# A change to a kernel

A Trainium2 kernel in Tile for eight cores. Each change is traced through the code before it is run; then its result is given, and at the end why.

## The inputs

From the reference program:

~~~python
D_MODEL = 1024
BATCH = 1
SEQ = 1024
DEPTH = 1
DEC_BATCH = 1
DEC_SEQ = 1024
PAST_LEN = 128
MIX_W = D_MODEL
POOL_W = MIX_W // 2
N_POOL = 4
POOL_GROUP = POOL_W // N_POOL
POOL_WINDOWS = (2, 4, 8, 16)
HEAD_DIM = 64
N_HEADS = (MIX_W - POOL_W) // HEAD_DIM
N_KV = 2
GROUP = N_HEADS // N_KV
Q_W = N_HEADS * HEAD_DIM
KV_W = N_KV * HEAD_DIM
IN_W = POOL_W + Q_W + 2 * KV_W
AX_DIM = HEAD_DIM // 2
ROPE_THETA = 10000.0
GRID_W = 64
Q_BLOCK = 128
D_FF = ((8 * D_MODEL // 3 + 255) // 256) * 256
PLE_DIM = 256
EPS = 1e-6
kernel_name = "hybrid_pool_gqa_axial_encoder"
_drawn_inputs = setup_float32
def setup_float32(seed: int = 0) -> dict:
    key = jax.random.key(0)
    ks = jax.random.split(key, 24)
    f32 = jnp.float32
    def nrm(k, shape, scale):
        return jax.random.normal(k, shape, f32) * scale
    def gain(k, shape):
        return 1.0 + 0.05 * jax.random.normal(k, shape, f32)
    return {
        "x_prompt": nrm(ks[0], (BATCH, SEQ, D_MODEL), 1.0),
        "x_sample": nrm(ks[1], (DEC_BATCH, DEC_SEQ, D_MODEL), 1.0),
        "p_prompt": nrm(ks[2], (DEPTH, BATCH, SEQ, PLE_DIM), 1.0),
        "p_sample": nrm(ks[3], (DEPTH, DEC_BATCH, DEC_SEQ, PLE_DIM), 1.0),
        "ln_mix_pre": gain(ks[4], (DEPTH, D_MODEL)),
        "ln_mix_post": gain(ks[5], (DEPTH, D_MODEL)),
        "w_in": nrm(ks[6], (DEPTH, D_MODEL, IN_W), D_MODEL ** -0.5),
        "pool_w": nrm(ks[7], (DEPTH, N_POOL, POOL_GROUP, POOL_GROUP), POOL_GROUP ** -0.5),
        "pool_scale": gain(ks[8], (DEPTH, POOL_W)),
        "q_norm": gain(ks[9], (DEPTH, HEAD_DIM)),
        "k_norm": gain(ks[10], (DEPTH, HEAD_DIM)),
        "w_out": nrm(ks[11], (DEPTH, MIX_W, D_MODEL), MIX_W ** -0.5),
        "ln_ffn_pre": gain(ks[12], (DEPTH, D_MODEL)),
        "ln_ffn_post": gain(ks[13], (DEPTH, D_MODEL)),
        "w_gate": nrm(ks[14], (DEPTH, D_MODEL, D_FF), D_MODEL ** -0.5),
        "w_up": nrm(ks[15], (DEPTH, D_MODEL, D_FF), D_MODEL ** -0.5),
        "w_down": nrm(ks[16], (DEPTH, D_FF, D_MODEL), D_FF ** -0.5),
        "w_ple_proj": nrm(ks[17], (DEPTH, PLE_DIM, D_MODEL), PLE_DIM ** -0.5),
        "w_ple_gate": nrm(ks[18], (DEPTH, D_MODEL, D_MODEL), D_MODEL ** -0.5),
        "b_ple_gate": nrm(ks[19], (DEPTH, D_MODEL), 0.02),
    }
def setup_float32(seed=0):
    import zlib
    import numpy as np
    out = dict(_drawn_inputs(seed))
    spreads = {}
    factors = {'q_norm': 8.0, 'k_norm': 8.0, 'b_ple_gate': 29.053}
    for name, (base, spread) in spreads.items():
        noise = np.random.default_rng([zlib.crc32(name.encode()), seed]).standard_normal(out[name].shape)
        drawn = base * np.exp(spread * noise) if base else spread * noise
        out[name] = __import__('jax').numpy.asarray(drawn.astype(out[name].dtype))
    for name, factor in factors.items():
        out[name] = (out[name] * factor).astype(out[name].dtype)
    return out
def setup_inputs():
    return {k: jnp.asarray(v).astype(jnp.bfloat16) for k, v in setup_float32(0).items()}
~~~

## The kernel

This version passes the check below. Parts that the changes do not touch are left out, as marked.

~~~python
import contextlib
import numpy as np
import concourse.bass as bass
import concourse.tile as tile
from concourse import mybir
from concourse.libnrt import PhysicalAddress, get_dma_mask_from_physical, logical_to_physical_core_id
from concourse.libnrt import TRN2_NUM_CORES_PER_NODE as NODE
BF = mybir.dt.bfloat16
F16 = mybir.dt.float16
F32 = mybir.dt.float32
ALU = mybir.AluOpType
ACT = mybir.ActivationFunctionType
AX = mybir.AxisListType
_SHARD = ("core_a", "core_b", "hbm")
EPS = 1e-6
WINDOWS = (2, 4, 8, 16)
MSCALE = 256.0
def input_shard_spec():
    return {
        "p_prompt": (None, None, _SHARD, None),
        "p_sample": (None, None, _SHARD, None),
    }
# ... lines 23 to 46 left out
def _route(logical, node_id_4):
    phys = [logical_to_physical_core_id(lg, node_id_4, trn_type="TRN2") for lg in (logical, logical - logical % 8)]
    return phys[1], get_dma_mask_from_physical(*phys)
def routes(arm):
    lg, node = arm.logical % NODE, arm.node_id_4
    first = lg - lg % 8
    total = sum(bin(_route(first + r, node)[1]).count("1") for r in range(1, 8))
    return (*_route(lg, node), total)
SAME_ARMS = [_route(lg, 0) for lg in range(NODE)] == [_route(lg, 1) for lg in range(NODE)]
def kernel(tc, ins, outs):
# ... lines 57 to 68 left out
    ET = mybir.EngineType
    pid = nc.partition_id()
    with contextlib.ExitStack() as stack, (
# ... lines 72 to 79 left out
        def pbank(shape, dt=F32, tag="st", bufs=3):
            return ps_pool.tile(shape, dt, name="ps_" + tag, tag=tag, bufs=bufs)
        phS = stack.enter_context(contextlib.ExitStack())
        psS = phS.enter_context(tc.psum_pool(name="psS", bufs=1))
        def pbig(shape, dt=F32):
            return psS.tile(shape, dt, name="ps_s", tag="s", bufs=2)
        warm = cst.tile([128, 512], BF, name="warm")
# ... lines 87 to 91 left out
        x_sb = act.tile([128, 2, 1024], BF, name="x_sb")
        for t in range(2):
            nc.sync.dma_start(out=x_sb[:, t, :], in_=xs[t][0, bass.ds(pid * 128, 128), :])
        id16 = cst.tile([128, 128], F16, name="id16")
        nc.scalar.dma_start(out=id16[:], in_=id16_d[:, :])
        g8 = cst.tile([8, 2, 128], BF, name="g8")
        nc.scalar.dma_start(out=g8[:, 0, :], in_=ins["ln_mix_pre"][0].rearrange("(a b) -> a b", a=8))
        qkn = cst.tile([128, 2, 64], BF, name="qkn")
        nc.scalar.dma_start(out=qkn[:, 0, :], in_=ins["k_norm"][0].partition_broadcast(128))
        rope = cst.tile([128, 128], F32, name="rope")
        nc.scalar.dma_start(out=rope[:], in_=rope_d[bass.ds(pid * 128, 128), :])
        nc.scalar.dma_start(out=qkn[:, 1, :], in_=ins["q_norm"][0].partition_broadcast(128))
        xh_sb = tmp.tile([128, 1024], BF, name="xh_sb", tag="h", bufs=2)[0:32, :]
# ... lines 105 to 110 left out
        hmask = cst.tile([32, 1], F32, name="hmask")
        nc.gpsimd.dma_start(out=hmask[:], in_=mask_d[bass.ds(pid * 32, 32), :])
        def wtile(src, ncols, pool=None, bufs=None):
            pool = pool or wr
            t_ = pool.tile([128, 4096], BF, name="wr", tag="wr")
            v = t_[:, 0:src.shape[1] * ncols].rearrange("p (a n) -> p a n", n=ncols)
            d = nc.sync.dma_start(out=v, in_=src)
            return v, d
        w_in_r = w_in.rearrange("(ko p) n -> p ko n", p=128)
        wkv, _ = wtile(w_in_r[:, :, 1024:1280], 256)
        kaug = p1.tile([65, 8, 2, 2, 128], F16, name="kaug")
        icnt = p1.tile([128, 4, 128], F16, name="icnt")
        wq = wr.tile([128, 4096], BF, name="wr", tag="wr").rearrange("p (a n) -> p a n", n=512)
        for hf in range(2):
# ... lines 125 to 128 left out
        p_sb = p1.tile([128, 2, 256], BF, name="p_sb")
        for t in range(2):
            nc.sync.dma_start(out=p_sb[:, t, :], in_=ps[t][0, 0])
        wu, _ = wtile(w_in_r[:, :, 0:512], 512)
        ones = cst.tile([128, 128], F16, name="ones")
        nc.vector.memset(ones[:], 1.0)
        onesb = cst.tile([1, 128], BF, name="onesb")
        nc.vector.memset(onesb[:], 1.0)
        mhalf = cst.tile([128, 8], F32, name="mhalf")
        nc.vector.memset(mhalf[:], -0.5)
        vaug = p1.tile([128, 8, 2, 2, 65], BF, name="vaug")
        mine_v = p1.tile([128, 2, 2, 65], BF, name="mine_v")
        nc.vector.memset(mine_v[:, :, :, 64:65], 1.0)
        idb = cst.tile([128, 128], BF, name="idb")
        nc.vector.tensor_copy(idb[:], id16[:])
        def vtile():
            return tmp.tile([128, 16], F32, name="var", tag="var", bufs=4)
        def sstile():
            return tmp.tile([128, 2], F32, name="ss", tag="ss", bufs=6)
        def square(src, acc, parts=128):
            junk = tmp.tile([128, 1024], BF, name="junk", tag="junk", bufs=1)[0:parts, 0:src.free_size()]
            nc.scalar.activation(junk, src, ACT.Square, accum_out=acc)
        def power(v, parts=128, n=1):
            r = tmp.tile([128, 8], F32, name="rstd", tag="rstd", bufs=6)[0:parts, 0:n]
            nc.gpsimd.tensor_tensor(out=r, in0=v, in1=mhalf[0:parts, 0:n], op=ALU.pow)
            return r
        def mean_eps(ss, eps):
            v = vtile()
            nc.vector.tensor_scalar(out=v[:, 0:1], in0=ss[:, 0:1], scalar1=1.0 / 1024, scalar2=eps, op0=ALU.mult, op1=ALU.add)
            nc.vector.scalar_tensor_tensor(out=v[:, 1:2], in0=ss[:, 1:2], scalar=1.0 / 1024, in1=v[:, 0:1], op0=ALU.mult, op1=ALU.add)
            return v[:, 1:2]
        hT = p1.tile([128, 8, 2, 144], F16, name="hT")
        gT = cst.tile([128, 2, 8], F32, name="gT")
        def gain_T(i):
            pg8 = pbank([128, 8], BF, tag="o", bufs=1)
            nc.tensor.transpose(pg8[:], g8[:, i, :], idb[0:8, 0:8])
            nc.vector.tensor_copy(gT[:, i, :], pg8[:])
        def x_T(t):
            pt = pbank([128, 8, 128], BF)
            for k in range(8):
                nc.tensor.transpose(pt[:, k, :], x_sb[:, t, k * 128:(k + 1) * 128], idb[:])
            for hf in range(2):
                ks = slice(hf * 4, hf * 4 + 4)
                nc.vector.tensor_tensor(out=hT[:, ks, t, 8:136], in0=pt[:, ks, :], in1=gT[:, 0, ks].unsqueeze(2).to_broadcast([128, 4, 128]), op=ALU.mult)
        gain_T(0)
        ssx = sstile()
        for t in range(2):
            x_T(t)
            square(x_sb[:, t, :], ssx[:, t:t + 1])
        epsx = cst.tile([128, 2], F32, name="epsx")
        vx = vtile()[:, 0:2]
        nc.vector.tensor_scalar(out=vx, in0=ssx[:], scalar1=1.0 / 1024, scalar2=EPS, op0=ALU.mult, op1=ALU.add)
        nc.vector.tensor_scalar(out=epsx[:], in0=vx, scalar1=EPS, scalar2=None, op0=ALU.mult)
        rx = power(vx, n=2)
        def table(i, sc):
            C = cst.tile([128, 64], F32, name=f"C{i}")
            S = cst.tile([128, 64], F32, name=f"S{i}")
            gn = qkn[:, i, :]
            nc.vector.scalar_tensor_tensor(out=C[:], in0=gn, scalar=sc, in1=rope[:, 0:64], op0=ALU.mult, op1=ALU.mult)
            gp = gn.rearrange("p (i two) -> p i two", two=2)
            Sv = S[:].rearrange("p (i two) -> p i two", two=2)
            rv = rope[:, 64:128].rearrange("p (i two) -> p i two", two=2)
            for a in range(2):
                nc.vector.scalar_tensor_tensor(out=Sv[:, :, a], in0=gp[:, :, 1 - a], scalar=sc, in1=rv[:, :, a], op0=ALU.mult, op1=ALU.mult)
            return C, S
        def rope_square(src, na, nb):
            n = na * nb
            sq = tmp.tile([128, 512], F32, name="sq", tag="t2k", bufs=5)
            nc.scalar.activation(sq[:, 0:n * 64].rearrange("p (a b d) -> p a b d", a=na, d=64), src, ACT.Square)
            return sq
        def rope_norm(src, sq, na, nb, tab, eps_ap, out, eng):
            C, S = tab
# ... lines 201 to 203 left out
            V = nc.vector
            def v4(t_):
                return t_[:, 0:n * 64].rearrange("p (a b d) -> p a b d", a=na, d=64)
            def h4(ap, a):
                return ap.rearrange("p a b (i two) -> p a b i two", two=2)[:, :, :, :, a]
            ss = tmp.tile([128, 16], F32, name="ssh", tag="ssh", bufs=3)
            t1 = tmp.tile([128, 512], F32, name="t1", tag="t2k", bufs=5)
            t2 = tmp.tile([128, 512], F32, name="t2", tag="t2k", bufs=5)
            def bc(ap, shape):
                return ap.unsqueeze(1).unsqueeze(1).to_broadcast(shape)
# ... lines 214 to 226 left out
        mine_k = p1.tile([128, 2, 128], F16, name="mine_k")
        mine_ka = p1.tile([64, 2, 2, 128], F16, name="mine_ka")
        every = p1.tile([128, 8, 2, 128], F16, name="every")
# ... lines 230 to 233 left out
        kro = tmp.tile([128, 2, 2, 64], F16, name="kro", tag="kro", bufs=1)
# ... lines 235 to 239 left out
        qT = p1.tile([128, 2, 4, 128], F16, name="qT")
        qaug = p1.tile([65, 2, 2, 2, 2, 128], F16, name="qaug")
        pqs = [None, None]
        def q_proj(t, k0, k1):
            if k0 == 0:
                pqs[t] = pbig([128, 2, 512])
            for k in range(k0, k1):
                nc.tensor.matmul(pqs[t][:, 0, :], lhsT=hT[:, k, t, 8:136], rhs=wq[:, k, :], start=(k == 0), stop=(k == 7))
        def q_view(t):
            return pqs[t][:, 0, :].rearrange("p (a h d) -> p a h d", a=1, d=64)
        def q_norm(t, sq, eng):
            qro = tmp.tile([128, 4, 2, 64], F16, name="qro", tag="qro", bufs=2)
            rope_norm(q_view(t), sq, 1, 8, tab_q, epsx[:, t:t + 1], qro[:].rearrange("p j g d -> p g j d"), eng)
            return qro
        def rope_norm_pool(src, sq):
            G = nc.gpsimd
            C, S = tab_q
            S2 = S[:].rearrange("p (i two) -> p i two", two=2)
            qro = tmp.tile([128, 4, 2, 64], F16, name="qro", tag="qro", bufs=2)
            t1 = tmp.tile([128, 512], F32, name="t1", tag="t2k", bufs=5)
            t2 = tmp.tile([128, 512], F32, name="t2", tag="t2k", bufs=5)
            def v3(t_):
                return t_[:].rearrange("p (h d) -> p h d", d=64)
            def h3(t_, a):
                return t_[:].rearrange("p (h i two) -> p h i two", two=2, i=32)[:, :, :, a]
            G.tensor_tensor(out=v3(t1), in0=v3(src), in1=C[:].unsqueeze(1).to_broadcast([128, 8, 64]), op=ALU.mult)
            for a in range(2):
                G.tensor_tensor(out=h3(t2, a), in0=h3(src, 1 - a), in1=S2[:, :, a].unsqueeze(1).to_broadcast([128, 8, 32]), op=ALU.mult)
            G.tensor_tensor(out=t1[:], in0=t1[:], in1=t2[:], op=ALU.add)
            ss = tmp.tile([128, 16], F32, name="ssh", tag="ssh", bufs=3)
            nc.vector.tensor_reduce(out=ss[:, 0:8], in_=v3(sq), axis=AX.X, op=ALU.add)
            v = vtile()
            nc.vector.tensor_scalar(out=v[:, 0:8], in0=ss[:, 0:8], scalar1=1.0 / 64, scalar2=epsx[:, 1:2], op0=ALU.mult, op1=ALU.add)
            y = power(v[:, 0:8], n=8)
            G.tensor_tensor(out=qro[:].rearrange("p j g d -> p g j d"), in0=t1[:].rearrange("p (g j d) -> p g j d", g=2, d=64),
                            in1=y.rearrange("p (g j) -> p g j", g=2).unsqueeze(3).to_broadcast([128, 2, 4, 64]), op=ALU.mult)
            return qro
        def q_transpose(t, qro):
            pqt = pbank([128, 4, 128], F16)
            for j in range(4):
                nc.tensor.transpose(pqt[:, j, :], qro[:, j, :, :].rearrange("p g d -> p (g d)"), id16[:])
            nc.scalar.copy(qT[:, t, :, :], pqt[:])
        def q_aug(t):
            for g in range(2):
                nc.vector.tensor_copy(qaug[0:64, t, :, g, :, :], qT[g * 64:(g + 1) * 64, t, :, :].rearrange("p (h j) k -> p h j k", h=2))
        for i in range(3):
            nc.tensor.matmul(wps[:, 0, :], lhsT=warm[:, 0:128], rhs=warm[:], start=True, stop=True)
        q_proj(0, 0, 8)
        ssh = sstile()[0:32, 0:1]
        square(xh_sb, ssh, 32)
        qsq0 = rope_square(q_view(0), 1, 8)
        pk = pbank([128, 2, 128], F16)
        for t in range(2):
            nc.tensor.transpose(pk[:, t, :], kro[:, t, :, :].rearrange("p g d -> p (g d)"), id16[:])
        pka = pbank([128, 2, 2, 128], F16)
        for g in range(2):
            for t in range(2):
                nc.tensor.transpose(pka[0:64, g, t, :], kro[:, t, g, :], id16[:])
        nc.vector.tensor_copy(mine_k[:], pk[:])
        nc.scalar.copy(mine_ka[:], pka[0:64])
        vh = vtile()[0:32, 0:1]
        nc.vector.tensor_scalar(out=vh, in0=ssh, scalar1=1.0 / 1024, scalar2=EPS, op0=ALU.mult, op1=ALU.add)
        ue = p1.tile([128, 4, 288], F32, name="ue")
        rb = p1.tile([128, 2, 144], F32, name="rb")
        GB = [list(range(8))]
        with tc.collective(replica_groups=GB, shared_outs=[every[:], kaug[0:64], vaug[:]], sems=3) as cc:
            inc = cc.remote_dma_broadcast_einops(every[:].rearrange("p r t k -> p r (t k)"), mine_k[:].rearrange("p t k -> p (t k)"), remote_sem=cc.sems[0], repeat="R p f -> S p R f")
            inc = cc.remote_dma_broadcast_einops(kaug[0:64].rearrange("p r g t k -> p r (g t k)"), mine_ka[:].rearrange("p g t k -> p (g t k)"), remote_sem=cc.sems[1], repeat="R p f -> S p R f")
            inc = cc.remote_dma_broadcast_einops(vaug[:].rearrange("p r t g d -> p r (t g d)"), mine_v[:].rearrange("p t g d -> p (t g d)"), remote_sem=cc.sems[2], repeat="R p f -> S p R f")
            trigger = cc.last_trigger
            rh = power(vh, 32)
            ph = pbank([128, 8, 32], BF)
            for k in range(8):
                nc.tensor.transpose(ph[:, k, :], xh_sb[:, k * 128:(k + 1) * 128], idb[0:32, 0:32])
            phv = ph[:].rearrange("p k (t s e) -> p k t s e", t=2, s=2)
            for t in range(2):
                for s in range(2):
                    nc.vector.tensor_tensor(out=hT[:, :, t, s * 136:s * 136 + 8], in0=phv[:, :, t, s, :], in1=gT[:, 0, :].unsqueeze(2).to_broadcast([128, 8, 8]), op=ALU.mult)
            q_proj(1, 0, 8)
            q0 = q_norm(0, qsq0, nc.vector)
            qs1 = tmp.tile([128, 512], F32, name="qs1", tag="t2k", bufs=5)
            nc.scalar.copy(qs1[:], pqs[1][:, 0, :])
            qsq1 = rope_square(q_view(1), 1, 8)
            q1 = rope_norm_pool(qs1, qsq1)
            rhm = tmp.tile([32, 1], F32, name="rhm", tag="rhm", bufs=1)
            nc.vector.tensor_tensor(out=rhm[:], in0=rh, in1=hmask[:], op=ALU.mult)
            dg = p1.tile([128, 3, 128], F16, name="dg")
            pT = p1.tile([128, 2, 2, 128], BF, name="pT")
            ppt = pbank([128, 2, 2, 128], BF)
            for t in range(2):
                for k in range(2):
                    nc.tensor.transpose(ppt[:, t, k, :], p_sb[:, t, k * 128:(k + 1) * 128], idb[:])
            nc.scalar.copy(pT[:], ppt[:])
            def u_proj(g):
                pu = pbank([128, 288])
                for k in range(8):
                    nc.tensor.matmul(pu[:], lhsT=wu[:, k, g * 128:(g + 1) * 128], rhs=hT[:, k, :, :].rearrange("p t e -> p (t e)"), start=(k == 0), stop=(k == 7))
                    if k == 3:
                        yield
                nc.scalar.copy(ue[:, g, :], pu[:])
                yield
            def u_scale(g):
                nc.gpsimd.tensor_tensor(out=ue[:, g, :], in0=ue[:, g, :], in1=rb[:].rearrange("p t e -> p (t e)"), op=ALU.mult)
            for _ in u_proj(0):
                pass
            q_transpose(0, q0)
            cc.wait_inc(cc.sems[0], inc, acquire=[every[:]])
            cc.wait_inc(cc.sems[1], inc, acquire=[kaug[0:64]])
            cc.wait_inc(cc.sems[2], inc, acquire=[vaug[:]])
        poolw = p1.tile([128, 4, 128], BF, name="poolw")
        wpp, first = wtile(w_pp.rearrange("(ko p) n -> p ko n", p=128), 1024)
        nc.sync.dma_start(out=poolw[:], in_=ins["pool_w"][0].rearrange("g c d -> c g d"))
        tc.add_manual_dep(first.ins, trigger.ins.name, mybir.DependencyInfo(mybir.DependencyClass.Sync, mybir.DependencyReason.DATA), reason="the exchange goes first")
        pscale = p1.tile([128, 512], BF, name="pscale")
        nc.sync.dma_start(out=pscale[:], in_=ins["pool_scale"][0].partition_broadcast(128))
        w_out_r = w_out.rearrange("(ko p) n -> p ko n", p=128)
        wo = [wtile(w_out_r[:, 4 * i:4 * i + 4, :], 1024)[0] for i in range(2)]
        gains = {}
        gains["ln_mix_post"] = cst.tile([128, 1024], BF, name="ln_mix_post")
        nc.sync.dma_start(out=gains["ln_mix_post"][:], in_=ins["ln_mix_post"][0].partition_broadcast(128))
        bple = cst.tile([1, 1024], BF, name="bple")
        nc.sync.dma_start(out=bple[:], in_=ins["b_ple_gate"][0:1, :])
        wg_r = w_gate.rearrange("(ko p) n -> p ko n", p=128)
        wu_r = w_up.rearrange("(ko p) n -> p ko n", p=128)
        wgt, wut = [], []
        def load_gu(i, pg=None, pu=None):
            n = min(512, 2816 - 512 * i)
            wgt.append(wtile(wg_r[:, :, 512 * i:512 * i + n], n, pg)[0])
            wut.append(wtile(wu_r[:, :, 512 * i:512 * i + n], n, pu)[0])
        for i in range(3):
            load_gu(i)
        mixT = act.tile([128, 8, 2, 128], BF, name="mixT")
        mT = p1.tile([128, 4, 2, 128], BF, name="mT")
        def mixer():
            uev = ue[:].rearrange("p g (t e) -> p g t e", t=2)
            nc.gpsimd.tensor_tensor(out=poolw[:], in0=poolw[:], in1=pscale[:].rearrange("p (g d) -> p g d", g=4), op=ALU.mult)
            prev = uev
            for g in range(4):
                w = WINDOWS[g]
                sh = max(1, w // 4)
                lo, hi = w // 2, 144 - (w // 2 - 1)
                a = p1.tile([128, 4, 2, 144], F32, name="a", tag="a", bufs=2)
                src = prev if g == 0 else prev[:, 1:5 - g]
                if g == 0:
                    i0, i1 = src[:, :, :, lo - 1:hi - 1], src[:, :, :, lo:hi]
                else:
                    i0, i1 = src[:, :, :, lo - sh:hi - sh], src[:, :, :, lo + sh:hi + sh]
                for t in range(2):
                    nc.gpsimd.tensor_tensor(out=a[:, 0:4 - g, t, lo:hi], in0=i0[:, :, t], in1=i1[:, :, t], op=ALU.add)
                md = tmp.tile([128, 2, 128], F32, name="md", tag="md", bufs=2)
                nc.gpsimd.tensor_tensor(out=md[:], in0=a[:, 0, :, 8:136], in1=icnt[:, g:g + 1, :].to_broadcast([128, 2, 128]), op=ALU.mult)
                nc.gpsimd.tensor_tensor(out=mT[:, g, :, :], in0=md[:], in1=uev[:, g, :, 8:136], op=ALU.subtract)
                prev = a
        poolws = poolw
        def pool_out(g):
            py = pbank([128, 2, 128])
            nc.tensor.matmul(py[:], lhsT=poolws[:, g, :], rhs=mT[:, g, :, :], start=True, stop=True)
            nc.scalar.copy(mixT[:, g, :, :], py[:])
        e_sb = act.tile([128, 2, 1024], BF, name="e_sb")
        def e_proj(t, hf):
            pe = pbank([128, 512])
            for k in range(2):
                nc.tensor.matmul(pe[:], lhsT=pT[:, t, k, :], rhs=wpp[:, k, hf * 512:(hf + 1) * 512], start=(k == 0), stop=(k == 1))
            nc.scalar.mul(e_sb[:, t, hf * 512:(hf + 1) * 512], pe[:], 0.5)
        pmaxs = [tmp.tile([128, 2, 2, 2], F32, name=f"pmax{n}", tag="pmax", bufs=4) for n in range(4)]
        def s_unit(n, j2, c):
            t, h = n // 2, n % 2
            sp = pbig([128, 2, 512])
            for g in range(2):
                nc.tensor.matmul(sp[:, g, :], lhsT=qT[g * 64:(g + 1) * 64, t, 2 * h + j2, :],
                                 rhs=every[g * 64:(g + 1) * 64, 4 * c:4 * c + 4, t, :], start=True, stop=True)
            nc.vector.tensor_reduce(out=pmaxs[n][:, c, :, j2], in_=sp[:], axis=AX.X, op=ALU.max)
        negms = [None] * 4
        def neg_max(n):
            mx = tmp.tile([128, 4], F32, name="mx", tag="mx", bufs=2)
            nc.vector.tensor_tensor(out=mx[:].rearrange("p (g j) -> p g j", g=2), in0=pmaxs[n][:, 0], in1=pmaxs[n][:, 1], op=ALU.max)
            negms[n] = tmp.tile([128, 4], F16, name="negm", tag="negm", bufs=2)
            nc.vector.tensor_scalar(out=negms[n][:], in0=mx[:], scalar1=-1.0 / MSCALE, scalar2=None, op0=ALU.mult)
        def m_row(n):
            t, h = n // 2, n % 2
            pm = pbank([128, 512])
            for i in range(4):
                nc.tensor.matmul(pm[64:65, i * 128:(i + 1) * 128], lhsT=negms[n][:, i:i + 1], rhs=id16[:], start=True, stop=True)
            nc.scalar.copy(qaug[64:65, t, h].rearrange("p g j k -> p (g j k)"), pm[64:65, :])
        attns = [tmp.tile([128, 2, 4, 64], BF, name=f"attn{t}", tag="attn", bufs=2) for t in range(2)]
        LAG = 3
        def attn_steps(n):
# ... lines 427 to 429 left out
            def pv(kb, PT):
                for i in range(4):
                    nc.tensor.matmul(po[:, i, :], lhsT=PT[:, i, :], rhs=vaug[:, kb, t, i // 2, :], start=(kb == 0 and i == 0), stop=(kb == 7 and i == 3), skip_group_check=True)
            for kb in range(8):
# ... lines 434 to 436 left out
                PT = p1.tile([128, 4, 128], BF, name="PT", tag="PT", bufs=6)
# ... lines 438 to 444 left out
            rs = tmp.tile([128, 4], F32, name="rs", tag="rs", bufs=2)
# ... lines 446 to 448 left out
        def attn_T(n):
            t, h = n // 2, n % 2
            pa = pbank([128, 2, 128], BF)
            for g in range(2):
                nc.tensor.transpose(pa[:, g, :], attns[t][:, g, 2 * h:2 * h + 2, :].rearrange("p j d -> p (j d)"), idb[:])
            for g in range(2):
                nc.scalar.copy(mixT[:, 4 + 2 * g + h, t, :], pa[:, g, :])
        def chain():
            for n in range(4):
                yield from attn_steps(n)
        units = [(n, j2, c) for n in range(4) for j2 in range(2) for c in range(2)]
        def rstd_rows():
            gain_T(1)
            for t in range(2):
                nc.scalar.activation(dg[:, t, :], id16[:], ACT.Copy, scale=rx[:, t:t + 1])
            nc.scalar.activation(dg[0:32, 2, 0:32], id16[0:32, 0:32], ACT.Copy, scale=rhm[:])
            prb = pbank([128, 288], tag="o", bufs=1)
            for t in range(2):
                nc.tensor.matmul(prb[:, t * 128:(t + 1) * 128], lhsT=ones[:], rhs=dg[:, t, :], start=True, stop=True)
            nc.tensor.matmul(prb[:, 256:288], lhsT=ones[0:32, :], rhs=dg[0:32, 2, 0:32], start=True, stop=True)
            nc.scalar.copy(rb[:, :, 8:136], prb[:, 0:256].rearrange("p (t e) -> p t e", t=2))
            prh = prb[:, 256:288].rearrange("p (t s e) -> p t s e", t=2, s=2)
            for s in range(2):
                nc.scalar.copy(rb[:, :, s * 136:s * 136 + 8], prh[:, :, s, :])
        def fills():
            for g in range(1, 4):
                yield from u_proj(g)
            e_proj(0, 0)
            yield
            q_transpose(1, q1)
            yield
            for i in range(1, 4):
                e_proj(i // 2, i % 2)
                yield
        fl = fills()
        nfill = {1: 2, 2: 1, 3: 1, 4: 2, 5: 2, 6: 1, 7: 1, 8: 1}
        at = chain()
        for i, u in enumerate(units):
            s_unit(*u)
            if i % 4 == 3:
                neg_max(i // 4)
            for _ in range(nfill.get(i, 0)):
                next(fl)
            if i == 1:
                rstd_rows()
            if i == 2:
                q_aug(0)
            if i == 8:
                q_aug(1)
            if i == 4:
                for g in range(4):
                    u_scale(g)
                mixer()
            if i >= 6:
                next(at)
                next(at)
            if i % 4 == 0 and i:
                m_row(i // 4 - 1)
            if i == 14:
# ... lines 508 to 512 left out
        phS.close()
        psW = stack.enter_context(tc.psum_pool(name="psW", bufs=4, reuse_waits="tile"))
        def pwide(dt=F32):
            return [psW.tile([128, 512], dt, name="ps_w", tag="w") for _ in range(2)]
        x1 = act.tile([128, 2, 1024], F32, name="x1")
        h2T = act.tile([128, 8, 2, 128], F16, name="h2T")
        KO = (0, 1, 2, 3, 4, 6, 5, 7)
        def half_stats(src, ss, hf, gain, sg):
            square(src[:], ss[:, hf:hf + 1])
            nc.vector.tensor_tensor(out=sg[:, hf * 512:hf * 512 + 512], in0=src[:], in1=gain[:, hf * 512:hf * 512 + 512], op=ALU.mult)
        def post_norm(ss, sg, base, out, eps):
            r = power(mean_eps(ss, eps))
            for hf in range(2):
                sl = slice(hf * 512, hf * 512 + 512)
                nc.vector.scalar_tensor_tensor(out=out[:, sl], in0=sg[:, sl], scalar=r, in1=base[:, sl], op0=ALU.mult, op1=ALU.add)
        def sgtile():
            return tmp.tile([128, 1024], F32, name="sgn", tag="n", bufs=1)
        pss, sgs = [None, None], [None, None]
        def w_out_steps(t, split):
            pm = pwide()
            pss[t], sgs[t] = sstile(), sgtile()
            order = [(hf, i) for hf in range(2) for i in range(8)]
            if split:
                order = [(hf, i) for hf in range(2) for i in range(6)] + [(hf, i) for hf in range(2) for i in (6, 7)]
            for hf, i in order:
                k = KO[i]
                nc.tensor.matmul(pm[hf][:], lhsT=mixT[:, k, t, :], rhs=wo[k // 4][:, k % 4, hf * 512:(hf + 1) * 512], start=(i == 0), stop=(i == 7))
                if i == 7 and not split:
                    half_stats(pm[hf], pss[t], hf, gains["ln_mix_post"], sgs[t])
                yield
            for hf in range(2) if split else ():
                half_stats(pm[hf], pss[t], hf, gains["ln_mix_post"], sgs[t])
            yield
        hs = [None, None]
        def mid_norm(t):
            r = power(mean_eps(pss[t], EPS))
            yield
            for hf in range(2):
                sl = slice(hf * 512, hf * 512 + 512)
                nc.vector.scalar_tensor_tensor(out=x1[:, t, sl], in0=sgs[t][:, sl], scalar=r, in1=x_sb[:, t, sl], op0=ALU.mult, op1=ALU.add)
            yield
            ss = sstile()
            for hf in range(2):
                square(x1[:, t, hf * 512:hf * 512 + 512], ss[:, hf:hf + 1])
            yield
            r = power(mean_eps(ss, EPS))
            yield
            hs[t] = tmp.tile([128, 1024], F16, name="h", tag="h", bufs=2)
            for hf in range(2):
                sl = slice(hf * 512, hf * 512 + 512)
                nc.vector.tensor_scalar(out=hs[t][:, sl], in0=x1[:, t, sl], scalar1=r, scalar2=None, op0=ALU.mult)
            yield
        def h2_T(t):
            pt = [pbank([128, 4, 128], F16) for _ in range(2)]
            for k in range(8):
                nc.tensor.transpose(pt[k // 4][:, k % 4, :], hs[t][:, k * 128:(k + 1) * 128], id16[:])
            nc.vector.tensor_tensor(out=h2T[:, 0:4, t, :], in0=pt[0][:], in1=gT[:, 1, 0:4].unsqueeze(2).to_broadcast([128, 4, 128]), op=ALU.mult)
            for k in range(4, 8):
                nc.scalar.activation(h2T[:, k, t, :], pt[1][:, k - 4, :], ACT.Copy, scale=gT[:, 1, k:k + 1])
        aT = act.tile([128, 22, 2, 128], BF, name="aT")
        def ffn(b, t0, nt):
            pg = pbank([128, 2, 256])
            i, o = b // 4, (b % 4) * 128
            n = nt * 128
            for a, w in enumerate((wgt, wut)):
                for k in range(8):
                    nc.tensor.matmul(pg[:, a, 0:n], lhsT=w[i][:, k, o:o + 128], rhs=h2T[:, k, t0:t0 + nt, :].rearrange("p t e -> p (t e)"), start=(k == 0), stop=(k == 7))
            th = tmp.tile([128, 256], F32, name="th", tag="th", bufs=3)
            nc.scalar.activation(th[:, 0:n], pg[:, 0, 0:n], ACT.Tanh, scale=0.5)
            sg = tmp.tile([128, 256], F32, name="sg", tag="sg", bufs=3)
            nc.vector.scalar_tensor_tensor(out=sg[:, 0:n], in0=th[:, 0:n], scalar=1.0, in1=pg[:, 0, 0:n], op0=ALU.add, op1=ALU.mult)
            nc.vector.tensor_tensor(out=aT[:, b, t0:t0 + nt, :].rearrange("p t e -> p (t e)"), in0=pg[:, 1, 0:n], in1=sg[:, 0:n], op=ALU.mult)
        def steps(it, n):
            for _ in range(n):
                next(it, None)
        w0, w1 = w_out_steps(0, False), w_out_steps(1, True)
        m0, m1 = mid_norm(0), mid_norm(1)
        m_row(3)
        for i in range(7):
            next(at)
            steps(w0, 2)
            if i == 5:
                attn_T(2)
        next(at)
        steps(w0, 2)
        next(m0)
        for i in range(3):
            next(at)
            steps(w1, 1)
        next(at)
        next(m0)
        steps(w1, 3)
        for _ in at:
            pass
        next(m0)
        steps(w1, 6)
        next(m0)
        attn_T(3)
        next(m0)
        steps(w1, 2)
        h2_T(0)
        steps(w1, 3)
        next(m1)
        early = 8
        for b in range(early):
            if b == 7:
                h2_T(1)
            ffn(b, 0, 1)
            if b < 4:
                next(m1)
        b0 = early
        ph1.close()
# ... lines 625 to 634 left out
        gains["ln_ffn_post"] = p2.tile([128, 1024], BF, name="ln_ffn_post")
        nc.sync.dma_start(out=gains["ln_ffn_post"][:], in_=ins["ln_ffn_post"][0].partition_broadcast(128))
        wpg_r = w_pg.rearrange("(ko p) n -> p ko n", p=128)
        wpg = [wtile(wpg_r[:, 4 * i:4 * i + 4, :], 1024)[0] for i in range(2)]
# ... lines 639 to 642 left out
        x2 = p2.tile([128, 2, 1024], F32, name="x2")
        x2T = p2.tile([128, 8, 2, 128], BF, name="x2T")
        gath = [wgt[3], wut[3], wgt[4], wut[4]]
        xbs = [None, None]
        def down_half(t, hf, pd, at=None, then=None):
            for k in range(22):
                if k == at:
                    then()
                nc.tensor.matmul(pd[hf][:], lhsT=aT[:, k, t, :], rhs=wd[k // 4][:, k % 4, hf * 512:(hf + 1) * 512], start=(k == 0), stop=(k == 21))
        def down_norm(t, ss, sg):
            post_norm(ss, sg, x1[:, t, :], x2[:, t, :], 4 * EPS)
            xbs[t] = tmp.tile([128, 1024], BF, name="xb", tag="h", bufs=2)
            for hf in range(2):
                nc.scalar.copy(xbs[t][:, hf * 512:hf * 512 + 512], x2[:, t, hf * 512:hf * 512 + 512])
        def x2_T(t):
            pt = [pbank([128, 4, 128], BF) for _ in range(2)]
            for k in range(8):
                nc.tensor.transpose(pt[k // 4][:, k % 4, :], xbs[t][:, k * 128:(k + 1) * 128], idb[:])
            for hf in range(2):
                (nc.scalar.copy if hf else nc.vector.tensor_copy)(x2T[:, hf * 4:hf * 4 + 4, t, :], pt[hf][:])
        pieces = [(0, 0, 512), (0, 512, 512)] + [(1, c, 256) for c in range(0, 1024, 256)]
        gv = [gath[t * 2 + c // 512][:, :, c % 512:c % 512 + n] for t, c, n in pieces]
        def ple_mm(t, c, n):
            sl = slice(c, c + n)
            pgt = pbank([128, 512])[:, 0:n]
            nc.tensor.matmul(pgt, lhsT=onesb[:], rhs=bple[:, sl], start=True, stop=False)
            for k in range(8):
                nc.tensor.matmul(pgt, lhsT=x2T[:, k, t, :], rhs=wpg[k // 4][:, k % 4, sl], start=False, stop=(k == 7))
            return pgt
        ys = [None] * len(pieces)
        def ple_gate(i, pgt):
            t, c, n = pieces[i]
            sl = slice(c, c + n)
            sg = tmp.tile([128, 512], F32, name="sgm", tag="t2k", bufs=5)[:, 0:n]
            nc.scalar.activation(sg, pgt, ACT.Tanh, scale=0.5)
            yield
            m = tmp.tile([128, 512], F32, name="eg", tag="t2k", bufs=5)[:, 0:n]
            nc.vector.scalar_tensor_tensor(out=m, in0=sg, scalar=1.0, in1=e_sb[:, t, sl], op0=ALU.add, op1=ALU.mult)
            yield
            ys[i] = tmp.tile([128, 512], BF, name="y", tag="y", bufs=6)[:, 0:n]
            nc.vector.tensor_tensor(out=ys[i], in0=m, in1=x2[:, t, sl], op=ALU.add)
        def send(cc, i):
            t, c, n = pieces[i]
            for arm in tc.SwitchCoreId([ET.Pool, ET.SP], n=NODE if SAME_ARMS else 2 * NODE):
                dst, mine, total = routes(arm)
                pa = PhysicalAddress.from_phys(dst)
                if arm.logical % 8:
                    cc.remote_dma(gv[i][:, arm.logical % 8, :], ys[i], remote_sem=cc.sems[i], pid=pa.pnc, routing_id=pa.rid, dma_engine_mask=mine)
                else:
                    if i == 0:
                        cc.wait_entry_barrier(synchronizes=[gt[:] for gt in gath])
                    cc.wait_inc(cc.sems[i], total, acquire=[gv[i][:, 1:8, :]])
                    nc.sync.dma_start(out=outs[t][0, 0:128, c:c + n], in_=ys[i])
                    nc.sync.dma_start(out=outs[t][0, 128:1024, c:c + n].rearrange("(r p) f -> p r f", p=128), in_=gv[i][:, 1:8, :])
        def stats(t):
            return pwide(), sstile(), sgtile()
        def half(t, hf, st, at=None, then=None):
            down_half(t, hf, st[0], at, then)
            half_stats(st[0][hf], st[1], hf, gains["ln_ffn_post"], st[2])
        st = stats(0)
        half(0, 0, st)
        half(0, 1, st)
        down_norm(0, st[1], st[2])
        with tc.collective(replica_groups=GB, shared_outs=[gt[:] for gt in gath], sems=len(pieces)) as cc:
            st = stats(1)
            half(1, 0, st, 17, lambda: x2_T(0))
            for _ in ple_gate(0, ple_mm(*pieces[0])):
                pass
            send(cc, 0)
            half(1, 1, st)
            g1 = ple_gate(1, ple_mm(*pieces[1]))
            next(g1)
            down_norm(1, st[1], st[2])
            next(g1)
            x2_T(1)
            for _ in g1:
                pass
            send(cc, 1)
            for i in range(2, len(pieces)):
                for _ in ple_gate(i, ple_mm(*pieces[i])):
                    pass
                send(cc, i)
        stack.close()
~~~

## The check

Each version is built for the chip and then run in the instruction-level simulator with its race detector on. The run must end, and the outputs must be finite and agree with the reference within bounds. A version can fail by a data race, a semaphore race, a deadlock, NaN or inf, wrong values, a read of memory that it has not written, or a refusal by the build. The simulator fills memory that was never written with NaN and refuses most reads of bytes that still belong to an earlier tile. Tile gives a tile its slot at its first write; tiles of one tag take their slots in the order in which the code first writes them, while other ready work may be reordered; a deadlock over slots is found when the kernel is built. The race detector takes semaphore waits and drains, with what follows from them, as order. Queue order serves between TensorE's matmuls and transposes, except in the row-tile case below; on another engine it does not order a compute instruction's write after an earlier compute instruction's read, whatever the distance. It also counts as data races, when nothing orders them, two engines on one PSUM bank and 32-partition quadrant, reads included; two matmuls from different row tiles of one tiling mode into one bank and quadrant; and two Pool instructions in which different Q7 cores both read or both write the same 16 partitions, the cores being counted from each operand's start partition. A wait on an engine's compute instruction covers its earlier compute instructions. Most reads of SBUF or PSUM bytes last written under another tensor's name are refused, padding included.

## Change 1, to the kernel above

~~~diff
--- before.py
+++ after.py
@@ -1,4 +1,5 @@
 import contextlib
+import types
 import numpy as np
 import concourse.bass as bass
 import concourse.tile as tile
@@ -164,17 +165,22 @@
             nc.tensor.transpose(pg8[:], g8[:, i, :], idb[0:8, 0:8])
             nc.vector.tensor_copy(gT[:, i, :], pg8[:])
         def x_T(t):
-            pt = pbank([128, 8, 128], BF)
+            pt = [pbank([128, 4, 128], BF) for _ in range(2)]
             for k in range(8):
-                nc.tensor.transpose(pt[:, k, :], x_sb[:, t, k * 128:(k + 1) * 128], idb[:])
+                nc.tensor.transpose(pt[k // 4][:, k % 4, :], x_sb[:, t, k * 128:(k + 1) * 128], idb[:])
             for hf in range(2):
                 ks = slice(hf * 4, hf * 4 + 4)
-                nc.vector.tensor_tensor(out=hT[:, ks, t, 8:136], in0=pt[:, ks, :], in1=gT[:, 0, ks].unsqueeze(2).to_broadcast([128, 4, 128]), op=ALU.mult)
+                if t and hf:
+                    for k in range(4, 8):
+                        nc.scalar.activation(hT[:, k, t, 8:136], pt[1][:, k - 4, :], ACT.Copy, scale=gT[:, 0, k:k + 1])
+                else:
+                    nc.vector.tensor_tensor(out=hT[:, ks, t, 8:136], in0=pt[hf][:], in1=gT[:, 0, ks].unsqueeze(2).to_broadcast([128, 4, 128]), op=ALU.mult)
         gain_T(0)
         ssx = sstile()
-        for t in range(2):
-            x_T(t)
-            square(x_sb[:, t, :], ssx[:, t:t + 1])
+        x_T(0)
+        square(x_sb[:, 0, :], ssx[:, 0:1])
+        x_T(1)
+        square(x_sb[:, 1, :], ssx[:, 1:2])
         epsx = cst.tile([128, 2], F32, name="epsx")
         vx = vtile()[:, 0:2]
         nc.vector.tensor_scalar(out=vx, in0=ssx[:], scalar1=1.0 / 1024, scalar2=EPS, op0=ALU.mult, op1=ALU.add)
@@ -279,9 +285,9 @@
             for j in range(4):
                 nc.tensor.transpose(pqt[:, j, :], qro[:, j, :, :].rearrange("p g d -> p (g d)"), id16[:])
             nc.scalar.copy(qT[:, t, :, :], pqt[:])
-        def q_aug(t):
+        def q_aug(t, eng):
             for g in range(2):
-                nc.vector.tensor_copy(qaug[0:64, t, :, g, :, :], qT[g * 64:(g + 1) * 64, t, :, :].rearrange("p (h j) k -> p h j k", h=2))
+                eng(qaug[0:64, t, :, g, :, :], qT[g * 64:(g + 1) * 64, t, :, :].rearrange("p (h j) k -> p h j k", h=2))
         for i in range(3):
             nc.tensor.matmul(wps[:, 0, :], lhsT=warm[:, 0:128], rhs=warm[:], start=True, stop=True)
         q_proj(0, 0, 8)
@@ -307,6 +313,8 @@
             inc = cc.remote_dma_broadcast_einops(kaug[0:64].rearrange("p r g t k -> p r (g t k)"), mine_ka[:].rearrange("p g t k -> p (g t k)"), remote_sem=cc.sems[1], repeat="R p f -> S p R f")
             inc = cc.remote_dma_broadcast_einops(vaug[:].rearrange("p r t g d -> p r (t g d)"), mine_v[:].rearrange("p t g d -> p (t g d)"), remote_sem=cc.sems[2], repeat="R p f -> S p R f")
             trigger = cc.last_trigger
+            q_proj(1, 0, 8)
+            q0 = q_norm(0, qsq0, nc.vector)
             rh = power(vh, 32)
             ph = pbank([128, 8, 32], BF)
             for k in range(8):
@@ -315,8 +323,6 @@
             for t in range(2):
                 for s in range(2):
                     nc.vector.tensor_tensor(out=hT[:, :, t, s * 136:s * 136 + 8], in0=phv[:, :, t, s, :], in1=gT[:, 0, :].unsqueeze(2).to_broadcast([128, 8, 8]), op=ALU.mult)
-            q_proj(1, 0, 8)
-            q0 = q_norm(0, qsq0, nc.vector)
             qs1 = tmp.tile([128, 512], F32, name="qs1", tag="t2k", bufs=5)
             nc.scalar.copy(qs1[:], pqs[1][:, 0, :])
             qsq1 = rope_square(q_view(1), 1, 8)
@@ -340,8 +346,6 @@
                 yield
             def u_scale(g):
                 nc.gpsimd.tensor_tensor(out=ue[:, g, :], in0=ue[:, g, :], in1=rb[:].rearrange("p t e -> p (t e)"), op=ALU.mult)
-            for _ in u_proj(0):
-                pass
             q_transpose(0, q0)
             cc.wait_inc(cc.sems[0], inc, acquire=[every[:]])
             cc.wait_inc(cc.sems[1], inc, acquire=[kaug[0:64]])
@@ -390,6 +394,8 @@
                 nc.gpsimd.tensor_tensor(out=md[:], in0=a[:, 0, :, 8:136], in1=icnt[:, g:g + 1, :].to_broadcast([128, 2, 128]), op=ALU.mult)
                 nc.gpsimd.tensor_tensor(out=mT[:, g, :, :], in0=md[:], in1=uev[:, g, :, 8:136], op=ALU.subtract)
                 prev = a
+                if g == 0:
+                    q_aug(1, nc.gpsimd.tensor_copy)
         poolws = poolw
         def pool_out(g):
             py = pbank([128, 2, 128])
@@ -471,7 +477,7 @@
             for s in range(2):
                 nc.scalar.copy(rb[:, :, s * 136:s * 136 + 8], prh[:, :, s, :])
         def fills():
-            for g in range(1, 4):
+            for g in range(4):
                 yield from u_proj(g)
             e_proj(0, 0)
             yield
@@ -481,7 +487,7 @@
                 e_proj(i // 2, i % 2)
                 yield
         fl = fills()
-        nfill = {1: 2, 2: 1, 3: 1, 4: 2, 5: 2, 6: 1, 7: 1, 8: 1}
+        nfill = {0: 1, 1: 2, 2: 1, 3: 2, 4: 2, 5: 2, 6: 1, 7: 1, 8: 1}
         at = chain()
         for i, u in enumerate(units):
             s_unit(*u)
@@ -492,9 +498,7 @@
             if i == 1:
                 rstd_rows()
             if i == 2:
-                q_aug(0)
-            if i == 8:
-                q_aug(1)
+                q_aug(0, nc.vector.tensor_copy)
             if i == 4:
                 for g in range(4):
                     u_scale(g)
@@ -517,39 +521,35 @@
         x1 = act.tile([128, 2, 1024], F32, name="x1")
         h2T = act.tile([128, 8, 2, 128], F16, name="h2T")
         KO = (0, 1, 2, 3, 4, 6, 5, 7)
-        def half_stats(src, ss, hf, gain, sg):
-            square(src[:], ss[:, hf:hf + 1])
-            nc.vector.tensor_tensor(out=sg[:, hf * 512:hf * 512 + 512], in0=src[:], in1=gain[:, hf * 512:hf * 512 + 512], op=ALU.mult)
-        def post_norm(ss, sg, base, out, eps):
-            r = power(mean_eps(ss, eps))
+        def half_stats(src, st, hf, gain, eps):
+            square(src[:], st.ss[:, hf:hf + 1])
+            if hf:
+                st.r = power(mean_eps(st.ss, eps))
+            nc.vector.tensor_tensor(out=st.sg[:, hf * 512:hf * 512 + 512], in0=src[:], in1=gain[:, hf * 512:hf * 512 + 512], op=ALU.mult)
+        def post_norm(st, base, out):
             for hf in range(2):
                 sl = slice(hf * 512, hf * 512 + 512)
-                nc.vector.scalar_tensor_tensor(out=out[:, sl], in0=sg[:, sl], scalar=r, in1=base[:, sl], op0=ALU.mult, op1=ALU.add)
-        def sgtile():
-            return tmp.tile([128, 1024], F32, name="sgn", tag="n", bufs=1)
-        pss, sgs = [None, None], [None, None]
+                nc.vector.scalar_tensor_tensor(out=out[:, sl], in0=st.sg[:, sl], scalar=st.r, in1=base[:, sl], op0=ALU.mult, op1=ALU.add)
+        def stats():
+            return types.SimpleNamespace(ss=sstile(), sg=tmp.tile([128, 1024], F32, name="sgn", tag="n", bufs=1), pm=pwide())
+        sts = [None, None]
         def w_out_steps(t, split):
-            pm = pwide()
-            pss[t], sgs[t] = sstile(), sgtile()
+            sts[t] = st = stats()
             order = [(hf, i) for hf in range(2) for i in range(8)]
             if split:
                 order = [(hf, i) for hf in range(2) for i in range(6)] + [(hf, i) for hf in range(2) for i in (6, 7)]
             for hf, i in order:
                 k = KO[i]
-                nc.tensor.matmul(pm[hf][:], lhsT=mixT[:, k, t, :], rhs=wo[k // 4][:, k % 4, hf * 512:(hf + 1) * 512], start=(i == 0), stop=(i == 7))
+                nc.tensor.matmul(st.pm[hf][:], lhsT=mixT[:, k, t, :], rhs=wo[k // 4][:, k % 4, hf * 512:(hf + 1) * 512], start=(i == 0), stop=(i == 7))
                 if i == 7 and not split:
-                    half_stats(pm[hf], pss[t], hf, gains["ln_mix_post"], sgs[t])
+                    half_stats(st.pm[hf], st, hf, gains["ln_mix_post"], EPS)
                 yield
             for hf in range(2) if split else ():
-                half_stats(pm[hf], pss[t], hf, gains["ln_mix_post"], sgs[t])
+                half_stats(st.pm[hf], st, hf, gains["ln_mix_post"], EPS)
             yield
         hs = [None, None]
         def mid_norm(t):
-            r = power(mean_eps(pss[t], EPS))
-            yield
-            for hf in range(2):
-                sl = slice(hf * 512, hf * 512 + 512)
-                nc.vector.scalar_tensor_tensor(out=x1[:, t, sl], in0=sgs[t][:, sl], scalar=r, in1=x_sb[:, t, sl], op0=ALU.mult, op1=ALU.add)
+            post_norm(sts[t], x_sb[:, t, :], x1[:, t, :])
             yield
             ss = sstile()
             for hf in range(2):
@@ -571,7 +571,7 @@
                 nc.scalar.activation(h2T[:, k, t, :], pt[1][:, k - 4, :], ACT.Copy, scale=gT[:, 1, k:k + 1])
         aT = act.tile([128, 22, 2, 128], BF, name="aT")
         def ffn(b, t0, nt):
-            pg = pbank([128, 2, 256])
+            pg = psW.tile([128, 2, 256], F32, name="ps_w", tag="w") if b % 2 else pbank([128, 2, 256])
             i, o = b // 4, (b % 4) * 128
             n = nt * 128
             for a, w in enumerate((wgt, wut)):
@@ -595,7 +595,6 @@
                 attn_T(2)
         next(at)
         steps(w0, 2)
-        next(m0)
         for i in range(3):
             next(at)
             steps(w1, 1)
@@ -605,14 +604,13 @@
         for _ in at:
             pass
         next(m0)
-        steps(w1, 6)
-        next(m0)
+        steps(w1, 3)
         attn_T(3)
         next(m0)
-        steps(w1, 2)
+        next(m0)
+        steps(w1, 3)
         h2_T(0)
-        steps(w1, 3)
-        next(m1)
+        steps(w1, 5)
         early = 8
         for b in range(early):
             if b == 7:
@@ -649,8 +647,8 @@
                 if k == at:
                     then()
                 nc.tensor.matmul(pd[hf][:], lhsT=aT[:, k, t, :], rhs=wd[k // 4][:, k % 4, hf * 512:(hf + 1) * 512], start=(k == 0), stop=(k == 21))
-        def down_norm(t, ss, sg):
-            post_norm(ss, sg, x1[:, t, :], x2[:, t, :], 4 * EPS)
+        def down_norm(t, st):
+            post_norm(st, x1[:, t, :], x2[:, t, :])
             xbs[t] = tmp.tile([128, 1024], BF, name="xb", tag="h", bufs=2)
             for hf in range(2):
                 nc.scalar.copy(xbs[t][:, hf * 512:hf * 512 + 512], x2[:, t, hf * 512:hf * 512 + 512])
@@ -694,17 +692,15 @@
                     cc.wait_inc(cc.sems[i], total, acquire=[gv[i][:, 1:8, :]])
                     nc.sync.dma_start(out=outs[t][0, 0:128, c:c + n], in_=ys[i])
                     nc.sync.dma_start(out=outs[t][0, 128:1024, c:c + n].rearrange("(r p) f -> p r f", p=128), in_=gv[i][:, 1:8, :])
-        def stats(t):
-            return pwide(), sstile(), sgtile()
         def half(t, hf, st, at=None, then=None):
-            down_half(t, hf, st[0], at, then)
-            half_stats(st[0][hf], st[1], hf, gains["ln_ffn_post"], st[2])
-        st = stats(0)
+            down_half(t, hf, st.pm, at, then)
+            half_stats(st.pm[hf], st, hf, gains["ln_ffn_post"], 4 * EPS)
+        st = stats()
         half(0, 0, st)
         half(0, 1, st)
-        down_norm(0, st[1], st[2])
+        down_norm(0, st)
         with tc.collective(replica_groups=GB, shared_outs=[gt[:] for gt in gath], sems=len(pieces)) as cc:
-            st = stats(1)
+            st = stats()
             half(1, 0, st, 17, lambda: x2_T(0))
             for _ in ple_gate(0, ple_mm(*pieces[0])):
                 pass
@@ -712,7 +708,7 @@
             half(1, 1, st)
             g1 = ple_gate(1, ple_mm(*pieces[1]))
             next(g1)
-            down_norm(1, st[1], st[2])
+            down_norm(1, st)
             next(g1)
             x2_T(1)
             for _ in g1:
~~~

### Trace

1. The diff, hunk by hunk.
   - The file imports `types`.
   - `x_T` takes two PSUM tiles `[128, 4, 128]` BF (tag "st", 3 slots) in place of one. For t=1, hf=1 the gain multiply moves to four ScalarE copies.
   - The `x_T`/`square` loop is unrolled in the same order.
   - `q_aug` takes an engine function.
   - `q_proj(1, 0, 8)` and `q0` move ahead of `rh` and `ph`.
   - `u_proj(0)` leaves the collective block.
   - `mixer()` calls `q_aug(1, nc.gpsimd.tensor_copy)` after its g=0 trip.
   - `fills()` starts at g=0, and `nfill` is `{0: 1, 1: 2, 2: 1, 3: 2, 4: 2, 5: 2, 6: 1, 7: 1, 8: 1}`.
   - The `i == 8` call of `q_aug(1)` goes, and `q_aug(0)` stays at `i == 2` on VectorE.
   - Statistics move into a namespace `st` with `ss`, `sg`, `pm`, `r`. `power` now runs inside `half_stats` at hf=1, and `mid_norm` loses one yield.
   - Odd `ffn` blocks use psW tag "w".
   - The step counts around `w1`, `m0`, `m1` change, and the down-projection callers follow the namespace.

2. `x_T`. A tile of 4·128·2 = 1024 bytes fits one bank. For t=1, VectorE reads only `pt[0]` and ScalarE only `pt[1]`, so the engines hold separate banks. The ScalarE input is bf16 in PSUM, which the Trainium skill's PSUM page permits for reads, and the scale `gT[:, 0, k:k + 1]` is a `[128, 1]` F32 operand written by `gain_T(0)`. Four tiles pass through three slots, and each is released by readers already issued. The hunk holds.

3. Moving `q_proj(1)`. It reads `hT[:, k, 1, 8:136]`, all written by `x_T(1)`. The halo columns 0:8 and 136:144 come from `ph` and are read only by `u_proj`, which now comes later still. `qs1` still follows `pqs[1]`. No reader is moved ahead of its writer here.

4. `fills()` against `nfill`. Each `u_proj(g)` yields twice, at k=3 and after the `ue` copy, so g=0..3 gives yields 1 to 8. `e_proj(0, 0)` ends at yield 9, `q_transpose(1, q1)` at yield 10, and three more `e_proj` at 11 to 13. The sum of `nfill` is 1+2+1+2+2+2+1+1+1 = 13, so no `next(fl)` runs off the end. Cumulative counts: i=0: 1, i=1: 3, i=2: 4, i=3: 6, i=4: 8, i=5: 10, i=8: 13. After the fills of i=4 all four `ue` groups are copied, and `u_scale` then reads `ue` and `rb`, the latter written by `rstd_rows()` at i=1. These operands are in place.

5. Is `qT[:, 1]` written when `mixer()` now reads it? The reader is `eng(qaug[0:64, t, :, g, :, :], qT[g * 64:(g + 1) * 64, t, :, :]...)` with t=1. The call is reached from `if i == 4:` ... `mixer()`, inside the trip `g == 0`. `mixer` is a plain function, so its body is traced entirely at i=4.
   - The only writer of `qT[:, 1]` in the printed lines is `nc.scalar.copy(qT[:, t, :, :], pqt[:])` in `q_transpose(1, q1)`.
   - That call sits between yields 9 and 10 of `fills()`. By step 4, eight yields are taken when `mixer()` runs, and the ninth and tenth come at i=5.
   - `q_transpose(0, q0)` in the collective block writes only t=0.
   - `qT` is a fresh p1 tile with no memset.

   So the copy is traced before its source has a writer.

6. Could the scheduler put the copy after the write? Tile takes dependencies from the traced access order. A read traced first makes the later `nc.scalar.copy` into `qT[:, 1]` wait on it as a write after a read; it does not make the read wait. The tile already has its slot through the t=0 write, so the build has no need to refuse. In the passing version the order was the reverse: `q_transpose(1)` at i=5, `q_aug(1)` at i=8. The Pool copies therefore read 64 partitions of `qT`, columns t=1, that nothing has written, and the simulator holds NaN there.

7. Consequence downstream. `qaug[0:64, 1]` receives those bytes and no later line rewrites them. The reader of `qaug` is inside the left-out part of `attn_steps`, so its use is not traced here. `s_unit` for n=2, 3 reads `qT` directly at i≥8, after the write at i=5, so the maxima are sound. The fault lies in the copy itself.

8. The Pool copies and their neighbours. For g=1 the input starts at partition 64 and the output at 0, so, counted from the start partition, core 0 reads partitions 64 to 79. The preceding `mT` subtract and the following `a` adds read 128 partitions from 0, where core 4 reads 64 to 79. The adds for g=1 need the earlier `a`, whose wait does not cover the copies between. Under the check's clause on Q7 cores, read without regard to bytes, this pair is a possible race; restricted to the same bytes it is none, because those instructions do not read `qT`. The suspicion stays open and below step 5.

9. Namespace and steps. `w0` yields 17 times; 7·2 + 2 = 16 steps reach i=7 of hf=1, so `st.r` is set before the first `next(m0)`. `mid_norm` yields four times, and `next(m0)` stands four times before `h2_T(0)`. `w1` receives 3+3+3+3+5 = 17 steps, and the 17th runs both split `half_stats`, ahead of the first `next(m1)` at b=0. Four `next(m1)` at b=0..3 precede `h2_T(1)` at b=7. `attn_T(3)` comes after 9 steps of `w1`, and the mixT indices 5 and 7 it writes are read at steps 13 to 16.

10. "sgn" has one slot. `post_norm(sts[0], ...)` is traced at the first `next(m0)`, and the t=1 `sg` is first written at `w1` step 17. In the down part `down_norm(0, st)` precedes `half(1, 0, ...)`. The odd `ffn` tile is 2·256·4 = 2048 bytes, one bank, and its slot frees after the same readers as before. The epsilons agree: EPS for the mixer, `4 * EPS` for the down-projection.

11. Weighing. The read in step 5 is certain on every schedule, since the later `nc.scalar.copy` into `qT[:, 1]` waits on it. The Q7 question in step 8 depends on how the clause applies. The forecast is a failure by reading the t=1 half of `qT` before anything has written it.

Verdict before the run: it reads memory that it has not written, or goes out of bounds (chance of passing: 3 in 100).

### Result

The version read memory that it had not written, or went out of bounds.

~~~text
concourse.bass_interp.WorkerFailure: Worker process crashed during simulation: 1 (exit code 1), 2 (exit code 1), 3 (exit code 1), 4 (exit code 1), 5 (exit code 1), 6 (exit code 1), 7 (exit code 1), 8 (exit code 1)
Worker 1 raised RuntimeError: Attempt to read data for sbuf tensor qT_273 (id: 48) accessed memory that's uninitialized
(The other workers' errors are in this exception's `raised`, and on stderr.)
~~~

## Trying a fix

Step 5 found it: `qT_273` is `qT`, whose t=1 half `q_aug(1, ...)` reads inside `mixer()` at i=4, before `q_transpose(1, q1)` at i=5. The copies must follow that write. Step 8's Pool copy from partition 64 is a second fault under the check's Q7 clause.

~~~diff
--- before.py
+++ after.py
@@ -288,5 +288,5 @@
         def q_aug(t, eng):
             for g in range(2):
-                eng(qaug[0:64, t, :, g, :, :], qT[g * 64:(g + 1) * 64, t, :, :].rearrange("p (h j) k -> p h j k", h=2))
+                (nc.vector.tensor_copy if g else eng)(qaug[0:64, t, :, g, :, :], qT[g * 64:(g + 1) * 64, t, :, :].rearrange("p (h j) k -> p h j k", h=2))
         for i in range(3):
             nc.tensor.matmul(wps[:, 0, :], lhsT=warm[:, 0:128], rhs=warm[:], start=True, stop=True)
@@ -395,6 +395,4 @@
                 nc.gpsimd.tensor_tensor(out=mT[:, g, :, :], in0=md[:], in1=uev[:, g, :, 8:136], op=ALU.subtract)
                 prev = a
-                if g == 0:
-                    q_aug(1, nc.gpsimd.tensor_copy)
         poolws = poolw
         def pool_out(g):
@@ -500,4 +498,6 @@
             if i == 2:
                 q_aug(0, nc.vector.tensor_copy)
+            if i == 5:
+                q_aug(1, nc.gpsimd.tensor_copy)
             if i == 4:
                 for g in range(4):
~~~

Ten fills are taken before the new call at i=5, so `q_transpose(1, q1)` has written the t=1 half and both copies wait for it. The Pool copy for g=0 starts at partition 0 on both operands, and g=1 runs on VectorE, so no Q7 core changes partitions. No tile or slot is added. The remaining risk is a fault in the reordered fills, the statistics or left-out attention lines that the early crash hid; a pass is likely. Chance of passing: 82 in 100.

The patched version passed the check.

The run confirms the first cure: both t=1 copies are now traced after `q_transpose(1, q1)`; nothing ran on a chip. "is a second fault" is unproven: step 8 left it open, and no run shown reports a race. The patch gives up the g=1 Pool copy and the place inside `mixer()`. Giving `nfill` 4 at i=4 and 0 at i=5 would also put the write first, untested.

## Why change 1 failed

Tile derives its waits from the traced order, so a read traced before the first write of its bytes never waits for that write. Before the change, `if i == 8:` placed `q_aug(1)` three trips after the fill that ran `q_transpose(1, q1)`, which was then the eighth, at i=5.

On a chip `qaug` would receive leftover SBUF bytes, and no printed line rewrites them. Its use is in left-out lines, so harm is likely, not run.

The trace in hindsight. The forecast was right. Step 5 decided it, with the count of eight fills in step 4; step 6 rightly saw that Tile would not reorder the read behind the write. Its 64 partitions are what each copy reads; the two together read all 128. Recounted and holding: 13 fills in all, 17 yields of `w_out_steps`, four of `mid_norm`, 17 steps of `w1`.

The Q7 doubt of step 8 stays open for the reader: the first run stopped at the unwritten read, and the patched version no longer has a Pool copy that starts at partition 64, so its pass does not test the point. Step 7 rested on the left-out part of `attn_steps` for the use of `qaug`, and said so.

To carry over. When a call moves into a function that is traced whole at one loop trip, count the generator steps taken before the call and check that the step writing its source is among them.
